# A change to a kernel

A Trainium2 kernel in raw Bass. Each change is traced through the code before it is run; then its result is given, and at the end why.

## The inputs

From the reference program:

~~~python
D_MODEL = 2048
BATCH = 1
SEQ = 256
DEPTH = 2
CHUNK = 64
Q_BLOCK = 128
N_MIXERS = 2
RMS_EPS = 1e-6
NEG_INF = -1e30
MLA_HEADS = 16
MLA_Q_RANK = 512
MLA_KV_RANK = 512
MLA_NOPE = 128
MLA_ROPE = 64
MLA_V = 128
MLA_QK = MLA_NOPE + MLA_ROPE
MLA_IN = MLA_Q_RANK + MLA_KV_RANK + MLA_ROPE
ROPE_THETA = 10000.0
FOX_HEADS = 16
FOX_HEAD_DIM = D_MODEL // FOX_HEADS
FOX_IN = 4 * D_MODEL + FOX_HEADS
PEER_HEADS = 8
PEER_N_KEYS = 128
PEER_N_EXPERTS = PEER_N_KEYS * PEER_N_KEYS
PEER_D_KEY = 256
PEER_D_HALF = PEER_D_KEY // 2
PEER_TOPK = 16
PEER_TOKEN_BLOCK = 128
kernel_name = 'hybrid_mla_fox_peer_streaming_encoder'
_drawn_inputs = setup_inputs
def setup_inputs(seed: int = 0) -> dict:
    key = jax.random.key(seed)
    ks = jax.random.split(key, 24)
    f32 = jnp.float32
    n_a = (DEPTH + N_MIXERS - 1) // N_MIXERS
    n_b = DEPTH // N_MIXERS
    def nrm(k, shape, scale):
        return jax.random.normal(k, shape, f32) * scale
    def gain(k, shape):
        return 1.0 + 0.02 * jax.random.normal(k, shape, f32)
    x = jax.random.normal(ks[0], (BATCH, SEQ, D_MODEL), f32)
    start = jax.random.randint(ks[1], (BATCH, 1), 0, 8 * SEQ, dtype=jnp.int32)
    positions = (start + jnp.arange(SEQ, dtype=jnp.int32)[None, :]).astype(jnp.int32)
    fox_b_f = jnp.linspace(1.0, 6.0, FOX_HEADS, dtype=f32)[None, :] + 0.1 * jax.random.normal(ks[15], (n_b, FOX_HEADS), f32)
    return {
        'x': x,
        'positions': positions,
        'norm_mix_g': gain(ks[2], (DEPTH, D_MODEL)),
        'norm_ffn_g': gain(ks[3], (DEPTH, D_MODEL)),
        'mla_w_in': nrm(ks[4], (n_a, D_MODEL, MLA_IN), D_MODEL ** -0.5),
        'mla_g_qa': gain(ks[5], (n_a, MLA_Q_RANK)),
        'mla_w_qb': nrm(ks[6], (n_a, MLA_Q_RANK, MLA_HEADS * MLA_QK), MLA_Q_RANK ** -0.5),
        'mla_g_kva': gain(ks[7], (n_a, MLA_KV_RANK)),
        'mla_w_kvb': nrm(ks[8], (n_a, MLA_KV_RANK, MLA_HEADS * (MLA_NOPE + MLA_V)), MLA_KV_RANK ** -0.5),
        'mla_g_q': gain(ks[9], (n_a, MLA_QK)),
        'mla_g_k': gain(ks[10], (n_a, MLA_QK)),
        'mla_w_o': nrm(ks[11], (n_a, MLA_HEADS * MLA_V, D_MODEL), (MLA_HEADS * MLA_V) ** -0.5),
        'fox_w_in': nrm(ks[12], (n_b, D_MODEL, FOX_IN), D_MODEL ** -0.5),
        'fox_b_f': fox_b_f,
        'fox_g_q': gain(ks[13], (n_b, FOX_HEAD_DIM)),
        'fox_g_k': gain(ks[14], (n_b, FOX_HEAD_DIM)),
        'fox_w_o': nrm(ks[16], (n_b, D_MODEL, D_MODEL), D_MODEL ** -0.5),
        'peer_w_q': nrm(ks[17], (DEPTH, D_MODEL, PEER_HEADS * PEER_D_KEY), D_MODEL ** -0.5),
        'peer_sub_keys': nrm(ks[18], (DEPTH, 2, PEER_N_KEYS, PEER_D_HALF), PEER_D_HALF ** -0.5),
        'peer_u': nrm(ks[19], (DEPTH, PEER_N_EXPERTS, D_MODEL), D_MODEL ** -0.5),
        'peer_v': nrm(ks[20], (DEPTH, PEER_N_EXPERTS, D_MODEL), PEER_HEADS ** -0.5),
    }
def setup_inputs(seed=0):
    import zlib
    import numpy as np
    out = dict(_drawn_inputs(seed))
    spreads = {}
    factors = {'mla_g_qa': 2.809, 'mla_g_q': 2.806, 'mla_g_k': 2.916, 'fox_g_q': 5.53, 'fox_g_k': 5.787}
    for name, (base, spread) in spreads.items():
        noise = np.random.default_rng([zlib.crc32(name.encode()), seed]).standard_normal(out[name].shape)
        drawn = base * np.exp(spread * noise) if base else spread * noise
        out[name] = jnp.asarray(drawn.astype(out[name].dtype))
    for name, factor in factors.items():
        out[name] = (out[name] * factor).astype(out[name].dtype)
    return out
~~~

## The kernel

This version passes the check below. Parts that the changes do not touch are left out, as marked.

~~~python
from contextlib import ExitStack
import numpy as np
import concourse.bass as bass
from concourse import mybir
ALU = mybir.AluOpType
ACT = mybir.ActivationFunctionType
AX_X = mybir.AxisListType.X
F32 = mybir.dt.float32
I32 = mybir.dt.int32
U32 = mybir.dt.uint32
F32R = mybir.dt.float32r
P = 128
NB = 2
T = NB * P
D = 2048
KC = D // P
# ... lines 17 to 23 left out
NOPE, ROPE, VDIM = 128, 64, 128
HALF = ROPE // 2
# ... lines 26 to 28 left out
PHEADS, KEYS, TOPK = 8, 128, 16
# ... lines 30 to 46 left out
STAGES = 4
MIX_AT = 1
# ... lines 49 to 53 left out
FFN_AT = 95
# ... lines 55 to 63 left out
class Events:
    def __init__(self, sem, n):
        self.sem, self.n = sem, n
    def credit(self, eng):
        eng.sem_inc(self.sem, self.n)
    def at(self, turn, event):
        return (turn + 1) * self.n + event + 1
    def done(self, eng, turn, event, back=0):
        eng.wait_ge(self.sem, self.at(turn, event) - back)
    def turn_before(self, eng, turn, event=None):
        eng.wait_ge(self.sem, self.at(turn, self.n - 1 if event is None else event) - self.n)
class Chain:
    def __init__(self, eng, sem):
        self.eng, self.sem, self.base, self.n = eng, sem, 0, 0
    def step(self, ins):
        ins.then_inc(self.sem, 1)
        self.n += 1
# ... lines 81 to 84 left out
        self.base, self.n = self.outer + i * per, 0
    def leave(self, turns):
        assert self.n == self.per, (self.n, self.per)
        self.base, self.n = self.outer + turns * self.per, 0
def rows_view(w):
    return w.rearrange("(k p) n -> p k n", p=P)
def hybrid_encoder(nc, x, positions, norm_mix_g, norm_ffn_g, mla_w_in, mla_g_qa, mla_w_qb, mla_g_kva,
                   mla_w_kvb, mla_g_q, mla_g_k, mla_w_o, fox_w_in, fox_b_f, fox_g_q, fox_g_k, fox_w_o,
                   peer_w_q, peer_sub_keys, peer_u, peer_v, inv_freq, out):
    with ExitStack() as ctx:
        def sb(name, shape, dt=F32):
            return ctx.enter_context(nc.sbuf_tensor(name, shape, dt))
# ... lines 97 to 101 left out
        def sem(name):
            return ctx.enter_context(nc.semaphore(name))
        resid = sb("resid", [P, NB, D])
        normed, normed_at = sb_and_place("normed", [P, NB, D])
        normedT, normedT_at = sb_and_place("normedT", [P, KC, T])
        share, share_at = sb_and_place("share", [P, NB * D])
        attnT = share[:, :].rearrange("p (k t) -> p k t", k=KC)
        wbuf, wbuf_at = sb_and_place("wbuf", [P, 2, KC, TILE])
        w_low = parts_over("w_low", wbuf_at, [KC, TILE])
        w_high = parts_over("w_high", wbuf_at + 4 * KC * TILE, [KC, TILE])
        x_high = parts_over("x_high", normedT_at, [KC, T])
        other = parts_over("other", normed_at, [KC, T])
        attn_lows = parts_over("attn_lows", share_at, [KC, T])
        room, room_at = sb_and_place("room", [P, 2 * RING * D])
        u_ring = room[:, 0:RING * D].rearrange("p (r d) -> p r d", r=RING)
        v_ring = room[:, RING * D:2 * RING * D].rearrange("p (r d) -> p r d", r=RING)
        taken = [0]
        def area(n, **dims):
            a = room[:, taken[0]:taken[0] + n]
            taken[0] += n
            if dims:
# ... lines 123 to 129 stand in the diff
        raw_k = area(NB * TILE, b=NB)
        raw_v = area(NB * TILE, b=NB)
        qn = area(NB * TILE, b=NB)
        kn = area(NB * TILE, b=NB)
        gate = area(NB * TILE, b=NB)
        qT = area(4 * T, h=4)
        kT = area(4 * T, h=4)
        qropeT = area(T)
        kropeT = area(T)
        masked = area(2 * T, r=2)
        probs = area(2 * T, r=2)
        probsT = area(2 * T, r=2, k=NB)
        og = area(2 * P, r=2)
        tmp_a = area(NB * 2 * ROPE, b=NB, h=2)
        tmp_b = area(NB * 2 * ROPE, b=NB, h=2)
        cqT = area(RC * T, c=RC)
        ckvT = area(RC * T, c=RC)
        rope_w = area(KC * ROPE, k=KC)
        rope_low = parts_over("rope_low", room_at + 4 * (taken[0] - KC * ROPE), [KC, ROPE])
        rope_high = parts_over("rope_high", room_at + 4 * taken[0], [KC, ROPE])
        taken[0] += KC * ROPE
        assert taken[0] <= 2 * RING * D
        scores = share[:, 0:D]
# ... lines 153 to 166 stand in the diff
        w_forget = trig[:, :].rearrange("p (k n) -> p k n", k=KC)
        g_qa, g_kva = share[:, 0:Q_RANK], share[:, Q_RANK:Q_RANK + KV_RANK]
        keys_n = share[:, 1024:1024 + 4 * P].rearrange("p (m d) -> p m d", m=4)
        ang = share[:, 1536:1536 + 4 * T // 4].rearrange("p (m b f) -> p m b f", m=4, b=NB)
        g_cols = sb("g_cols", [P, 4])
        g_qrope = sb("g_qrope", [P, ROPE])
        g_krope = sb("g_krope", [P, ROPE])
        b_f = sb("b_f", [P, HEADS])
        k_rot = sb("k_rot", [P, NB, ROPE])
        fl = k_rot[:, :, :].rearrange("p b r -> p (b r)")[:, 0:6 * HEADS].rearrange("p (m h) -> p m h", m=6)
        keysT = sb("keysT", [P, 4, KEYS])
        stat = sb("stat", [P, 96])
        n_sum, n_root, n_inv = stat[:, 0:2], stat[:, 2:4], stat[:, 4:6]
        h_sum, h_root, h_inv = stat[:, 8:16], stat[:, 16:24], stat[:, 24:32]
        row_max, neg_max, row_sum, inv_sum = (stat[:, 32 + 8 * i:40 + 8 * i] for i in range(4))
        rope_sum = stat[:, 64:66]
# ... lines 183 to 188 stand in the diff
        pick2 = work_flat[:, 0:2 * KEYS].rearrange("p (c n) -> p c n", c=2)
        cand2 = work_flat[:, 2 * KEYS:4 * KEYS]
        onehot = work
        top_s = sb("top_s", [P, 2, TOPK])
        top_i = sb("top_i", [P, 2, TOPK], U32)
        top_if = sb("top_if", [P, 2, TOPK])
        cand = sb("cand", [P, TOPK * TOPK])
        best = sb("best", [P, TOPK])
        best_pos = sb("best_pos", [P, TOPK], U32)
        pair = sb("pair", [P, 2, TOPK], U32)
        pair_f = sb("pair_f", [P, 2 * TOPK])
        key_f = sb("key_f", [P, 2 * TOPK])
        soft = sb("soft", [P, 4])
        soft_e = sb("soft_e", [P, TOPK])
        gates = sb("gates", [P, 2, TOPK])
        index = sb("index", [P, 2, TOPK], U32)
        dots = sb("dots", [P, RING])
        acts = sb("acts", [P, 2, RING])
        diag = sb("diag", [P, RING, P])
        pq_tile = wbuf[:, :, :, :].rearrange("p h k n -> p (h k n)").rearrange("p (r k n) -> p r k n", r=PQ_TILES, k=KC)
        stage = wbuf[:, 0].rearrange("p k n -> p (k n)").rearrange("p (s c n) -> p s c n", s=STAGES, c=4)
# ... lines 210 to 226 left out
        b_attnT = normedT[:, :, :].rearrange("p k t -> p (k t)")[:, KC * P:2 * KC * P].rearrange(
            "p (k t) -> p k t", k=KC)
        psum = ctx.enter_context(nc.psum_tensor("psum", [P, 8, TILE], F32))
# ... lines 230 to 240 left out
        gains_loaded = sem("gains_loaded")
        held = {e: sem(f"held_{e}") for e in ("pool", "dve", "act")}
        dve_steps, act_steps = sem("dve_steps"), sem("act_steps")
        w_full = [sem(f"w_full{i}") for i in range(2)]
        w_used = [sem(f"w_used{i}") for i in range(2)]
# ... lines 246 to 251 stand in the diff
                             "rope_done"))
        unit_high, unit_low, unit_used = sem("unit_high"), sem("unit_low"), sem("unit_used")
        forget_loaded = sem("forget_loaded")
        stage_full = [sem(f"stage_full{r}") for r in range(STAGES)]
        stage_used = sem("stage_used")
        bn_root, bn_done, bt_full, bt_done = (sem(n) for n in ("bn_root", "bn_done", "bt_full", "bt_done"))
# ... lines 258 to 260 left out
        s_full, s_masked, s_neg, s_exp, pt_full, pt_done, o_full, og_done, ot_full, ot_done = (
            sem(n) for n in ("s_full", "s_masked", "s_neg", "s_exp", "pt_full", "pt_done", "o_full", "og_done",
                             "ot_full", "ot_done"))
# ... lines 264 to 289 left out
        class Attn:
            def __init__(self, layer, nh, tiles, w0, g0):
# ... lines 292 to 297 left out
                def ev(name, n):
                    return Events(sem(f"{name}{layer}"), n)
# ... lines 300 to 312 left out
                self.ot_done = ev("ot_done", nj)
            def turn(self, n0, g, t):
                return (n0 + t) % 2, (n0 + t) // 2 + (self.tiles // 2) * g
            def w(self, g, t):
                return self.turn(self.w0, g, t)
            def g(self, g, t):
                return self.turn(self.g0, g, t)
        W_MLA = 0
# ... lines 321 to 324 left out
        G_MLA = G_IN + 2
        G_O0 = G_MLA + 2 * 8
        mla = Attn(0, 2, 2, W_MLA, G_MLA)
        S_O, G_O = (S_O0,), (G_O0,)
        def stage_of(job, m):
            n = LOADS * job + m
# ... lines 331 to 338 stand in the diff
            return after(job, M_IN + 8 * i + 7)
        def out_summed(job, w):
            return after(job, M_OUT + OUT_LOADS.index((w, 7)))
        def pq_summed(job, w):
            return after(job, M_PQ + 8 * w + 7)
# ... lines 344 to 351 left out
            return half, number + i
        def quarter(tile, q, n=TILE):
# ... lines 354 to 359 stand in the diff
        @block.sync
        def _(sp):
            def load_tile(half, number, parts):
                sp.wait_ge(w_used[half], number + 1)
                assert len(parts) == 4
                for dst, src in parts:
                    sp.dma_start(dst, src).then_inc(w_full[half], 16)
            def quarters(half, w, cols, n):
# ... lines 368 to 378 stand in the diff
                        if q < 3:
                            sp.wait_ge(unit_used, 3 * (n + 2 * i - 1) + q + 1)
                        else:
                            half, number = psum_tile_before(n, i)
                            sp.wait_ge(g_full[half], 2 * number + 2)
                    sp.dma_start(values(q, width), w[:, 4 * q:4 * q + 4, cols]).then_inc(unit_full[q], 16)
            def all_used(n):
                half, number = psum_tile(n)
                sp.wait_ge(g_full[half], 2 * number + 2)
            def halves_used(n):
                for half in range(2):
                    sp.wait_ge(w_used[half], n // 2 + 1)
            def small_operands():
                count = 0
# ... lines 393 to 399 stand in the diff
                    (g_cols[:, 3:4], fox_g_k.rearrange("o p -> p o")),
                    (g_qrope[:, :], mla_g_q[0:1, NOPE:MLA_QK].broadcast_to([P, ROPE])),
                    (g_krope[:, :], mla_g_k[0:1, NOPE:MLA_QK].broadcast_to([P, ROPE])),
                    (g_qa[:, :], mla_g_qa.broadcast_to([P, Q_RANK])),
                    (g_kva[:, :], mla_g_kva.broadcast_to([P, KV_RANK])),
                    (b_f[:, :], fox_b_f.broadcast_to([P, HEADS])),
                    (keys_n[:, :, :], peer_sub_keys.rearrange("l c n d -> n (l c) d")),
                ):
                    sp.dma_start(dst, src).then_inc(small_loaded, 16)
# ... lines 409 to 411 left out
            sp.dma_start(rope_w, w_in[:, :, Q_RANK + KV_RANK:Q_RANK + KV_RANK + ROPE]).then_inc(rope_loaded, 16)
# ... lines 413 to 418 left out
            with sp.Fori(0, mla.groups) as g:
                for t, (w, n) in enumerate(((w_qb, 2 * MLA_QK), (w_kvb, 2 * (NOPE + VDIM)))):
                    half, number = mla.w(g, t)
                    load_tile(half, number, quarters(half, w, bass.ds(g * n, n), n))
            halves_used(W_PQ0)
            w = rows_view(mla_w_o[0])
# ... lines 425 to 432 stand in the diff
                r = h % PQ_TILES
                if h >= PQ_TILES:
                    sp.wait_ge(queried, h - PQ_TILES + 1)
                for q in range(4):
                    sp.dma_start(pq_tile[:, r, 4 * q:4 * q + 4, :],
                                 w[:, 4 * q:4 * q + 4, h * 2 * P:(h + 1) * 2 * P]).then_inc(pq_full[r], 16)
            fw = rows_view(fox_w_in[0])
            sp.wait_ge(o_added, 1)
            sp.dma_start(w_forget, fw[:, :, 4 * D:4 * D + HEADS]).then_inc(forget_loaded, 16)
            sp.wait_ge(queried, PHEADS - 2)
            def staged(job, m):
                n = LOADS * job + m
# ... lines 445 to 467 stand in the diff
            for b in range(NB):
                sp.wait_ge(peer_added, NB + b + 1)
                sp.dma_start(out[0, b * P:(b + 1) * P, :], resid[:, b, :]).then_inc(stored, 16)
            sp.wait_ge(stored, 16 * NB)
        @block.gpsimd
        def _(pool):
# ... lines 474 to 477 left out
            made(pool.memset(ident[:, :], 0.0))
# ... lines 479 to 484 left out
            made(pool.affine_select(out=ident[:, :], in_=ident[:, :], compare_op=ALU.not_equal, fill=1.0,
# ... lines 486 to 536 left out
        def _(pe):
            for s in (*w_used,):
                pe.sem_inc(s, 1)
            def transpose(dst, src, k=P):
                return pe.transpose(dst, src, ident[0:k, 0:k])
            def block_transposes(p, b):
                pe.wait_ge(norm_done, 2 * p + b + 1)
                for q in range(4):
                    if b and p % 2:
                        pe.wait_ge(ht_done, 8 * p + q + 1)
                    bank = q if p % 2 else 4 * b + q
                    for c in range(4):
# ... lines 549 to 554 stand in the diff
                pe.wait_ge(ht_low, 8 * (p // 2 + 1))
            def split_gemm(n, i, width, high, low, chunks_ready=None, steps=()):
                gh, gn = psum_tile_at(n, i)
                for q in range(4):
# ... lines 559 to 561 left out
                    for b in range(NB):
                        if q == 0:
                            pe.wait_ge(evac[gh], 2 * gn + b + 1)
                        for c in range(4):
                            k = 4 * q + c
                            rows = slice(b * P, (b + 1) * P)
                            dst = gbank(gh, b)[:, 0:width]
                            pe.matmul(dst, high[:, k, rows], w_high[:, k, 0:width], start=k == 0, stop=False)
                            pe.matmul(dst, high[:, k, rows], w_low[:, k, 0:width], start=False, stop=False)
                            last = pe.matmul(dst, low[:, k, rows], w_high[:, k, 0:width],
                                             start=False, stop=k == KC - 1)
# ... lines 573 to 578 left out
            def used(wh):
                pe.sem_inc(w_used[wh], 1)
# ... lines 581 to 683 left out
            def release(g, t):
                (wh, wn), (gh, gn) = mla.w(g, t), mla.g(g, t)
                pe.wait_ge(g_full[gh], 2 * gn + 2)
                pe.sem_inc(w_used[wh], 1)
# ... lines 688 to 728 left out
            def match(h):
                pe.wait_ge(query_full, 2 * h + 2)
                pe.sem_inc(queried, 1)
# ... lines 732 to 738 left out
            def first_head():
                def first_queries(b):
                    pe.wait_ge(ht_done, 8 + 4 * (b + 1))
                    for c in range(2):
                        for k in range(KC):
                            last = pe.matmul(psum[:, 4 + c, b * P:(b + 1) * P], pq_tile[:, 0, k, c * P:(c + 1) * P],
                                             normedT[:, k, b * P:(b + 1) * P], start=k == 0, stop=k == KC - 1)
                        last.then_inc(first_query, 1)
                def first_matches(b):
                    pe.wait_ge(first_copied, 2 * (b + 1))
                    for c in range(2):
# ... lines 750 to 757 stand in the diff
                first_queries(1)
                pe.wait_ge(first_query, 4)
                pe.sem_inc(queried, 1)
                pe.sem_inc(query_full, 2)
                first_matches(1)
            def accumulate(n):
# ... lines 764 to 769 left out
                pe.wait_ge(v_full[r], 16 * (n // RING + 1))
                for q in range(PE_BANKS):
# ... lines 772 to 787 stand in the diff
                        last = transpose(psum[:, 3 + q, c * P:(c + 1) * P], normed[:, b, k * P:(k + 1) * P])
                    last.then_inc(bt_full, 1)
            def forget(b, q):
# ... lines 791 to 793 left out
                for k in range(4 * q, 4 * q + 4):
                    last = pe.matmul(psum[:, 7, 0:HEADS], b_xT[:, k, :], w_forget[:, k, :],
                                     start=k == 0, stop=k == KC - 1)
# ... lines 797 to 804 left out
            def gemm_eighth(job, m, e, bank, src):
                r, turn = stage_of(job, m)
                pe.wait_ge(stage_full[r], 16 * (turn + 1))
# ... lines 808 to 812 left out
                last.then_inc(stage_used, 1)
# ... lines 814 to 841 left out
            def probs_turned(b, h):
# ... lines 843 to 845 left out
                pe.wait_ge(ot_done, max(HEADS * b + h // GHEADS * GHEADS, number - 2))
# ... lines 847 to 859 left out
            def out_turned(b, h):
                number = HEADS * b + h
                pe.wait_ge(og_done, number + 1)
                pe.wait_ge(ot_done, number)
                pe.wait_ge(pt_done, number + (2 if h % GHEADS < GHEADS - 1 else 1))
                transpose(psum[:, 7, T:T + P], b_og[:, :]).then_inc(ot_full, 1)
            def out_eighth(b, half, e):
# ... lines 867 to 871 left out
                pe.wait_ge(ot_done, HEADS * b + 2 * e + 2)
                gemm_eighth(b, M_OUT + OUT_LOADS.index((half, e)), e, OUT_BANKS[half], b_attnT)
            def pq_eighth(b, half, e):
# ... lines 875 to 878 left out
                gemm_eighth(b, M_PQ + 8 * half + e, e, 3, b_xT)
# ... lines 880 to 888 left out
            def pq_scores(b, i):
# ... lines 890 to 893 left out
                for c in range(4):
                    last = pe.matmul(psum[:, 6, c * KEYS:(c + 1) * KEYS], b_qT[:, c, :], keysT[:, 2 + c % 2, :],
# ... lines 896 to 901 stand in the diff
                    forget(b, at - IN_AT)
                if at == IN_AT + 7:
# ... lines 904 to 932 left out
            def peer():
                first_head()
                for n in range(UNITS * SLOTS):
# ... lines 936 to 941 left out
                        if s == MATCH_AT:
                            match(h)
# ... lines 944 to 949 stand in the diff
            rope_transposes()
            latent()
            mla_groups()
            out_projection(mla)
            peer()
        @block.scalar
        def _(act):
            chain = Chain(act, act_steps)
            for s in evac:
                act.sem_inc(s, 2)
# ... lines 960 to 1045 left out
            def attention_steps(at, g, between=None):
# ... lines 1047 to 1061 left out
                def out_copy(j):
                    h, b = at.jobs[j]
                    at.o_full.done(act, g, j)
                    act.sem_inc(held["act"], 1)
                    nc.scalar.activation(attnT[:, bass.ds(at.nh * g + h, 1), b * P:(b + 1) * P], o_bank(j % 2).unsqueeze(1),
                                         ACT.Copy).then_inc(at.ot_done.sem, 1)
# ... lines 1068 to 1132 left out
            def first_head():
# ... lines 1134 to 1140 left out
                act.sem_inc(query_done, 2)
# ... lines 1142 to 1163 left out
            def b_copies(b, ffn, quads):
                for q in quads:
                    act.wait_ge(bt_full, 8 * b + 4 * ffn + q + 1)
# ... lines 1167 to 1174 left out
            def in_copy(b, i):
                g, t = i // 4, i % 4
                act.wait_ge(stage_used, in_summed(b, i))
# ... lines 1178 to 1220 left out
            def out_copy(b, h):
                act.wait_ge(ot_full, HEADS * b + h + 1)
                nc.scalar.activation(b_attnT[:, h, :], psum[:, 7, T:T + P], ACT.Copy).then_inc(ot_done, 1)
            def pq_copy(b, half):
                act.wait_ge(stage_used, pq_summed(b, half))
# ... lines 1226 to 1236 left out
            def job(b, at):
# ... lines 1238 to 1302 left out
            for m in range(2):
                last = nc.scalar.activation(ang[:, 2 + m], ang[:, m], ACT.Sin)
# ... lines 1305 to 1307 left out
            out_projection(mla)
# ... lines 1309 to 1311 left out
        def _(dve):
            V = nc.vector
            chain = Chain(dve, dve_steps)
            def step(ins):
                chain.step(ins)
            def hold():
                dve.sem_inc(held["dve"], 1)
# ... lines 1319 to 1328 stand in the diff
                step(V.tensor_scalar(ang[:, 1], ang[:, 1], ROUND_MAGIC, None, ALU.subtract))
                for part in (PI_A, PI_B, PI_C):
                    chain.settle()
                    step(V.scalar_tensor_tensor(out=ang[:, 0], in0=ang[:, 1], scalar=-part, in1=ang[:, 0],
                                                op0=ALU.mult, op1=ALU.add))
                chain.settle()
                step(V.tensor_scalar(ang[:, 0], ang[:, 0], PI_SAFE, -PI_SAFE, ALU.min, ALU.max))
                chain.settle()
                step(V.scalar_tensor_tensor(out=ang[:, 1], in0=ang[:, 0], scalar=-1.0, in1=ang[:, 0],
                                            op0=ALU.mult, op1=ALU.max))
                chain.settle()
                V.tensor_scalar(ang[:, 1], ang[:, 1], -1.0, TWO_PI / 4, ALU.mult, ALU.add).then_inc(angles_ready, 1)
                step(V.tensor_scalar(g_cols[:, 0:1], g_cols[:, 0:1], MLA_QK ** -0.5, None, ALU.mult))
                step(V.tensor_scalar(g_cols[:, 2:3], g_cols[:, 2:3], HD ** -0.5, None, ALU.mult))
                step(V.tensor_scalar(g_qrope[:, :], g_qrope[:, :], MLA_QK ** -0.5, None, ALU.mult))
                dve.wait_ge(trig_ready, 1)
                step(V.tensor_scalar(sin2[:, :, 0:HALF], ang[:, 2], -1.0, None, ALU.mult))
                step(V.tensor_copy(sin2[:, :, HALF:ROPE], ang[:, 2]))
                step(V.tensor_copy(cos2[:, :, 0:HALF], ang[:, 3]))
                step(V.tensor_copy(cos2[:, :, HALF:ROPE], ang[:, 3]))
                chain.settle()
            def norm(p):
                for b in range(NB):
# ... lines 1352 to 1360 stand in the diff
                        for q in range(4):
                            dve.wait_ge(ht_done, 8 * p + 4 * b + q + 1)
                            chunks, rows = slice(4 * q, 4 * q + 4), slice(b * P, (b + 1) * P)
                            V.tensor_tensor(other[:, chunks, rows],
                                            psum[:, 4 * b + q, :].rearrange("p (k t) -> p k t", k=4),
                                            x_high[:, chunks, rows], ALU.subtract).then_inc(ht_low, 1)
            def sum_squares(src, junk, dst):
                return V.tensor_tensor_reduce(junk, src, src, 1.0, 0.0, ALU.mult, ALU.add, dst)
            def rotate(dst, src, b, heads, ta, tb):
                def over_heads(a):
                    return a.unsqueeze(1).broadcast_to([P, heads, a.shape[-1]])
                step(V.tensor_tensor(ta, src, over_heads(cos2[:, b, :]), ALU.mult))
                step(V.tensor_tensor(tb[:, :, 0:HALF], src[:, :, HALF:ROPE], over_heads(sin2[:, b, 0:HALF]), ALU.mult))
                step(V.tensor_tensor(tb[:, :, HALF:ROPE], src[:, :, 0:HALF], over_heads(sin2[:, b, HALF:ROPE]), ALU.mult))
                chain.settle()
                return V.tensor_tensor(dst, ta, tb, ALU.add)
            def latent():
# ... lines 1378 to 1387 left out
                for t, (raw, g) in enumerate(((raw_q, g_qa), (raw_k, g_kva))):
# ... lines 1389 to 1395 left out
                    for b in range(NB):
                        V.scalar_tensor_tensor(out=(qn, kn)[t][:, b, :], in0=raw[:, b, :],
                                               scalar=l_inv[:, 2 * t + b:2 * t + b + 1], in1=g[:, :],
                                               op0=ALU.mult, op1=ALU.mult).then_inc(lat_norm, 1)
            def head_norms(at, g, kind, part=None):
# ... lines 1401 to 1430 left out
                for b in range(NB):
                    def per_head(n):
                        return inv[:, b * nh:(b + 1) * nh].unsqueeze(2).broadcast_to([P, nh, n])
                    if at.fox:
                        V.tensor_tensor(dst[:, b, :].rearrange("p (h d) -> p h d", h=nh),
                                        raw[:, b, :].rearrange("p (h d) -> p h d", h=nh), per_head(P),
                                        ALU.mult).then_inc(at.qk_norm.sem, 1)
# ... lines 1438 to 1448 left out
                    else:
                        src = raw[:, b, :].rearrange("p (h d) -> p h d", h=nh)
                        step(V.tensor_tensor(nope, src[:, :, 0:NOPE], per_head(NOPE), ALU.mult))
                        V.tensor_tensor(rope, k_rot[:, b, :].unsqueeze(1).broadcast_to([P, nh, ROPE]),
                                        per_head(ROPE), ALU.mult).then_inc(at.qk_norm.sem, 1)
            def attention(at, g, between=None):
                nj = len(at.jobs)
                mask = mask_fox if at.fox else mask_mla
                def mask_and_max(j):
# ... lines 1458 to 1465 left out
                    V.tensor_scalar(neg_max[:, j:j + 1], row_max[:, j:j + 1], -1.0, None,
                                    ALU.mult).then_inc(at.negated.sem, 1)
                def scale(j):
                    h, b = at.jobs[j]
                    rows = probs[:, j % 2, 0:(b + 1) * P]
# ... lines 1471 to 1473 left out
                    V.tensor_scalar(rows, rows, inv_sum[:, j:j + 1], None, ALU.mult).then_inc(at.scaled.sem, 1)
# ... lines 1475 to 1481 left out
            def groups(at):
# ... lines 1483 to 1499 left out
            def add_projection(at):
                for c in range(4):
                    dve.wait_ge(attn_high, 4 * at.layer + c + 1)
# ... lines 1503 to 1515 left out
                dve.sem_inc(o_added, 1)
            def choose(number, part):
                layer, b, p = number // (NB * PHEADS), number // PHEADS % NB, number % 2
# ... lines 1519 to 1524 left out
                if part == 0:
# ... lines 1526 to 1538 left out
                    if number < PHEADS:
                        dve.sem_inc(pick_used, 1)
# ... lines 1541 to 1543 left out
                if part == 1:
# ... lines 1545 to 1559 left out
                    V.tensor_scalar(soft[:, 0:1], best[:, 0:1], -1.0, None, ALU.mult).then_inc(best_ready, 1)
                if part == 2:
# ... lines 1562 to 1584 left out
                    V.tensor_scalar(gates[:, p, :], soft_e[:, :], soft[:, 2:3], None, ALU.mult).then_inc(gate_ready, 1)
            def dot(n):
# ... lines 1587 to 1590 left out
                V.tensor_tensor_reduce(u_ring[:, r, :], u_ring[:, r, :], normed[:, b, :], 1.0, 0.0,
                                       ALU.mult, ALU.add, dots[:, r:r + 1]).then_inc(dot_done, 1)
            def axpy(n):
# ... lines 1594 to 1598 left out
                V.scalar_tensor_tensor(out=resid[:, b, PE_COLS:D], in0=v_ring[:, r, PE_COLS:D],
                                       scalar=acts[:, 1, r:r + 1], in1=resid[:, b, PE_COLS:D],
                                       op0=ALU.mult, op1=ALU.add).then_inc(axpy_done, 1)
# ... lines 1602 to 1604 left out
                dve.wait_ge(axpy_done, (window + 1) * WINDOW)
                V.tensor_tensor(resid[:, b, 0:PE_COLS], psum[:, 0:PE_BANKS, :].rearrange("p q n -> p (q n)"),
                                resid[:, b, 0:PE_COLS], ALU.add).then_inc(peer_added, 1)
# ... lines 1608 to 1622 stand in the diff
                chain.settle()
                step(V.tensor_scalar(fl[:, 2, :], fl[:, 0, :], 0.0, None, ALU.min))
                V.scalar_tensor_tensor(out=fl[:, 1, :], in0=fl[:, 0, :], scalar=-1.0, in1=fl[:, 0, :],
                                       op0=ALU.mult, op1=ALU.max).then_inc(forget_in, 1)
# ... lines 1627 to 1630 left out
            def decays(b):
                dve.wait_ge(decay_full, b + 1)
                V.tensor_scalar(decayT[0:HEADS, b * P:(b + 1) * P], psum[0:HEADS, 7, 0:P], -1.0, None,
                                ALU.mult).then_inc(decay_ready, 1)
# ... lines 1635 to 1643 left out
            def qk_norm(b, g, kind):
# ... lines 1645 to 1648 left out
                V.tensor_tensor(src, src, h_inv[:, 0:GHEADS].unsqueeze(2).broadcast_to([P, GHEADS, P]),
                                ALU.mult).then_inc(qk_normed, 1)
            def mask_and_max(b, h):
# ... lines 1652 to 1657 left out
                V.tensor_scalar(neg_max[:, c:c + 1], row_max[:, c:c + 1], -1.0, None, ALU.mult).then_inc(s_neg, 1)
            def gated(b, h):
# ... lines 1660 to 1665 left out
                V.scalar_tensor_tensor(out=b_og, in0=psum[:, 5, 0:P], scalar=inv_sum[:, c:c + 1],
                                       in1=b_gate[b][:, j * P:(j + 1) * P],
                                       op0=ALU.mult, op1=ALU.mult).then_inc(og_done, 1)
            def out_add(b, half):
                dve.wait_ge(stage_used, out_summed(b, half))
# ... lines 1671 to 1674 left out
            def job(b, at):
# ... lines 1676 to 1743 left out
~~~

## The check

Each version is built for the chip and then run in the instruction-level simulator with its race detector on. The run must end, and the outputs must be finite and agree with the reference within bounds. A version can fail by a data race, a semaphore race, a deadlock, NaN or inf, wrong values, a read of memory that it has not written, or a refusal by the build. The simulator fills memory that was never written with NaN and refuses most reads of bytes that still belong to an earlier tile. The race detector takes semaphore waits and drains, with what follows from them, as order. Queue order serves between TensorE's matmuls and transposes, except in the row-tile case below; on another engine it does not order a compute instruction's write after an earlier compute instruction's read, whatever the distance. It also counts as data races, when nothing orders them, two engines on one PSUM bank and 32-partition quadrant, reads included; two matmuls from different row tiles of one tiling mode into one bank and quadrant; and two Pool instructions in which different Q7 cores both read or both write the same 16 partitions, the cores being counted from each operand's start partition. A wait on an engine's compute instruction covers its earlier compute instructions. Most reads of SBUF or PSUM bytes last written under another tensor's name are refused, padding included.

## Change 1, to the kernel above

~~~diff
--- before.py
+++ after.py
@@ -123,7 +123,6 @@
                 names = list(dims)
                 a = a.rearrange(f"p ({' '.join(names)} rest) -> p {' '.join(names)} rest", **dims)
             return a
-        gain_row = area(D)
         squares = area(NB * D, b=NB)
         taken[0] = 0
         raw_q = area(NB * TILE, b=NB)
@@ -153,14 +152,13 @@
         peer_qT = share[:, D:D + 2 * T].rearrange("p (c t) -> p c t", c=2)
         scores_ahead = share[:, D:2 * D]
         ident = sb("ident", [P, P])
+        gains = sb("gains", [P, P])
         mask_mla = sb("mask_mla", [P, T])
         decayT = mask_mla
         mask_fox = sb("mask_fox", [P, T])
         upto = sb("upto", [P, T])
         iota = sb("iota", [P, TOPK])
-        inv_row = sb("inv_row", [P, HALF])
         pos_i = sb("pos_i", [P, NB], I32)
-        pos_f = sb("pos_f", [P, NB])
         trig = sb("trig", [P, 2 * NB * ROPE])
         cos2 = trig[:, 0:NB * ROPE].rearrange("p (b r) -> p b r", b=NB)
         sin2 = trig[:, NB * ROPE:2 * NB * ROPE].rearrange("p (b r) -> p b r", b=NB)
@@ -183,6 +181,7 @@
         l_sum, l_root, l_inv = stat[:, 68:72], stat[:, 72:76], stat[:, 76:80]
         k_sum, k_root, k_inv = stat[:, 80:84], stat[:, 84:88], stat[:, 88:92]
         pick = sb("pick", [P, 2, KEYS])
+        inv_row, pos_f = pick[:, 0, 0:HALF], pick[:, 1, 0:NB]
         work = sb("work", [P, 2 * TOPK, TOPK])
         work_flat = work[:, :, :].rearrange("p a b -> p (a b)")
         pick_flat = pick[:, :, :].rearrange("p c n -> p (c n)")
@@ -246,6 +245,7 @@
         g_full = [sem(f"g_full{i}") for i in range(2)]
         evac = [sem(f"evac{i}") for i in range(2)]
         norm_root, norm_done = sem("norm_root"), sem("norm_done")
+        gain_full = sem("gain_full")
         unit_full = [sem(f"unit_full{q}") for q in range(4)]
         rope_loaded, rope_split, rope_split2, rope_full, rope_out, rope_turned, rope_done = (
             sem(n) for n in ("rope_loaded", "rope_split", "rope_split2", "rope_full", "rope_out", "rope_turned",
@@ -331,8 +331,8 @@
             return n % STAGES, n // STAGES
         def wide(r):
             return stage[:, r].rearrange("p c n -> p (c n)").rearrange("p (c n) -> p c n", c=2)
-        M_MIX, M_IN, M_OUT, M_FFN, M_PQ = 0, 1, 65, 81, 82
-        LOADS = 98
+        M_IN, M_OUT, M_PQ = 0, 64, 80
+        LOADS = 96
         def after(job, m):
             return LOADS * job + m + 1
         def in_summed(job, i):
@@ -354,6 +354,8 @@
             return tile[:, 4 * q:4 * q + 4, 0:n]
         def values(q, n=TILE):
             return wbuf[:, 0, 4 * q:4 * q + 4, 0:n]
+        def gain_bank(p):
+            return psum[:, 4:8, :] if p < 2 else psum[:, 3:7, :]
         N_CONST = 9
         N_SMALL = 13
         block = ctx.enter_context(nc.Block())
@@ -368,11 +370,11 @@
                 step = w.shape[1] // 4
                 return [(wbuf[:, half, q * step:(q + 1) * step, 0:n], w[:, q * step:(q + 1) * step, cols])
                         for q in range(4)]
-            def load_gains(p, g):
-                sp.dma_start(gain_row, g.broadcast_to([P, D])).then_inc(gains_loaded, 16)
             for b in range(NB):
                 sp.dma_start(resid[:, b, :], x[0, b * P:(b + 1) * P, :]).then_inc(x_loaded[b], 16)
-            load_gains(0, norm_mix_g[0:1, :])
+            for i, g in enumerate((norm_mix_g, norm_ffn_g)):
+                sp.dma_start(gains[2 * KC * i:2 * KC * (i + 1), :],
+                             g.rearrange("l (k d) -> (l k) d", d=P)).then_inc(gains_loaded, 16)
             def load_quarters(n, i, w, cols, width=TILE, free=False):
                 for q in range(4):
                     if not free:
@@ -393,7 +395,7 @@
                 for dst, src in (
                     (pos_i[:, 0:1], positions[0:1, 0:P].rearrange("o p -> p o")),
                     (pos_i[:, 1:2], positions[0:1, P:T].rearrange("o p -> p o")),
-                    (inv_row[:, :], inv_freq.broadcast_to([P, HALF])),
+                    (inv_row, inv_freq.broadcast_to([P, HALF])),
                     (g_cols[:, 0:1], mla_g_q[0:1, 0:NOPE].rearrange("o p -> p o")),
                     (g_cols[:, 1:2], mla_g_k[0:1, 0:NOPE].rearrange("o p -> p o")),
                     (g_cols[:, 2:3], fox_g_q.rearrange("o p -> p o")),
@@ -425,8 +427,6 @@
             with sp.Fori(0, 2) as i:
                 for t in range(2):
                     load_quarters(S_O0 + t, i, w, bass.ds(i * 2 * TILE + t * TILE, TILE))
-            mla.ot_done.done(sp, mla.groups - 1, mla.ot_done.n - 1)
-            load_gains(1, norm_ffn_g[0:1, :])
             all_used(S_O0 + 3)
             w = rows_view(peer_w_q[0])
             for h in range(PHEADS):
@@ -445,23 +445,17 @@
                 if n >= STAGES:
                     sp.wait_ge(stage_used, n - STAGES + 1)
                 return n % STAGES
-            def stage_gain(job, m, g):
-                r = staged(job, m)
-                sp.dma_start(stage[:, r].rearrange("p c n -> p (c n)"),
-                             g.broadcast_to([P, D])).then_inc(stage_full[r], 16)
             def stage_wide(job, m, w, e, c0):
                 r = staged(job, m)
                 sp.dma_start(wide(r), w[:, 2 * e:2 * e + 2, c0:c0 + WIDE]).then_inc(stage_full[r], 16)
             ow, qw = rows_view(fox_w_o[0]), rows_view(peer_w_q[1])
             for job in range(NB):
-                stage_gain(job, M_MIX, norm_mix_g[1:2, :])
                 for g in range(2):
                     for t in range(4):
                         for e in range(8):
                             stage_wide(job, M_IN + 32 * g + 8 * t + e, fw, e, t * D + g * WIDE)
                 for m, (half, e) in enumerate(OUT_LOADS):
                     stage_wide(job, M_OUT + m, ow, e, half * WIDE)
-                stage_gain(job, M_FFN, norm_ffn_g[1:2, :])
                 for half in range(2):
                     for e in range(8):
                         stage_wide(job, M_PQ + 8 * half + e, qw, e, half * WIDE)
@@ -549,6 +543,16 @@
                         k = 4 * q + c
                         last = transpose(psum[:, bank, c * P:(c + 1) * P], normed[:, b, k * P:(k + 1) * P])
                     last.then_inc(ht_full, 1)
+            def gain_rows(p):
+                layer, ffn = ((0, 0), (0, 1), (1, 0), (1, 1), (1, 0), (1, 1))[p]
+                if p == 0:
+                    pe.wait_ge(gains_loaded, 32)
+                rows = gain_bank(p).rearrange("p q n -> p (q n)")
+                for k in range(KC):
+                    row = KC * (2 * ffn + layer) + k
+                    last = pe.matmul(rows[:, k * P:(k + 1) * P], ident[0:4 * KC, row:row + 1].broadcast_to([4 * KC, P]),
+                                     gains[0:4 * KC, :], start=True, stop=True)
+                last.then_inc(gain_full, 1)
             def norm_transposes(p):
                 for b in range(NB):
                     block_transposes(p, b)
@@ -750,8 +754,10 @@
                         last = pe.matmul(psum[:, 6 + b, c * KEYS:(c + 1) * KEYS], peer_qT[:, c, b * P:(b + 1) * P],
                                          keysT[:, c, :], start=True, stop=True)
                     last.then_inc(match_full if b else first_match, 1)
+                gain_rows(1)
                 block_transposes(1, 0)
                 pe.wait_ge(pq_full[0], 64)
+                pe.wait_ge(norm_done, 4)
                 first_queries(0)
                 block_transposes(1, 1)
                 first_matches(0)
@@ -772,16 +778,18 @@
                     mm = pe.matmul(psum[:, q, :], diag[:, r, :], v_ring[:, r, q * TILE:(q + 1) * TILE],
                                    start=at == 0, stop=at == WINDOW - 1, skip_group_check=True)
                 mm.then_inc(mm_done, 1)
-            def b_transposes(b, ffn, quads):
-                pe.wait_ge(bn_done, 2 * b + ffn + 1)
-                if not ffn and quads[0] == 0:
+            def b_gain_rows(b, ffn):
+                if not ffn:
                     if b == 0:
                         pe.wait_ge(match_done, PHEADS)
                     else:
                         pe.wait_ge(pq_evac, 2 * b)
                         pe.wait_ge(score_done, 4 * b)
-                if ffn and quads[0] == 0:
+                else:
                     pe.wait_ge(out_added, 2 * (b + 1))
+                gain_rows(2 + 2 * b + ffn)
+            def b_transposes(b, ffn, quads):
+                pe.wait_ge(bn_done, 2 * b + ffn + 1)
                 for q in quads:
                     for c in range(4):
                         k = 4 * q + c
@@ -896,6 +904,10 @@
                                      start=True, stop=True)
                 last.then_inc(score_full, 1)
             def job(b, at):
+                if at == MIX_AT:
+                    b_gain_rows(b, 0)
+                if at == FFN_AT:
+                    b_gain_rows(b, 1)
                 if MIX_AT + 2 <= at < MIX_AT + 4:
                     b_transposes(b, 0, range(2 * (at - MIX_AT - 2), 2 * (at - MIX_AT - 1)))
                 if IN_AT <= at < IN_AT + 4:
@@ -944,6 +956,7 @@
                     if window in (1, 2):
                         job(window - 1, at)
             pe.wait_ge(consts_made, N_CONST)
+            gain_rows(0)
             norm_transposes(0)
             rope_keys()
             sub_keys()
@@ -1319,10 +1332,10 @@
             def angles():
                 dve.wait_ge(small_loaded, 16 * N_SMALL)
                 dve.wait_ge(consts_made, N_CONST)
-                step(V.tensor_copy(pos_f[:, :], pos_i[:, :]))
+                step(V.tensor_copy(pos_f, pos_i[:, :]))
                 chain.settle()
                 for b in range(NB):
-                    step(V.tensor_scalar(ang[:, 0, b, :], inv_row[:, :], pos_f[:, b:b + 1], None, ALU.mult))
+                    step(V.tensor_scalar(ang[:, 0, b, :], inv_row, pos_f[:, b:b + 1], None, ALU.mult))
                 chain.settle()
                 step(V.tensor_scalar(ang[:, 1], ang[:, 0], 1.0 / TWO_PI, ROUND_MAGIC, ALU.mult, ALU.add))
                 chain.settle()
@@ -1352,9 +1365,10 @@
                     dve.wait_ge(norm_root, 2 * p + b + 1)
                     step(V.reciprocal(n_inv[:, b:b + 1], n_root[:, b:b + 1]))
                     chain.settle()
-                    dve.wait_ge(gains_loaded, 16 * (p + 1))
+                    dve.wait_ge(gain_full, p + 1)
                     V.scalar_tensor_tensor(out=normed[:, b, :], in0=resid[:, b, :], scalar=n_inv[:, b:b + 1],
-                                           in1=gain_row, op0=ALU.mult, op1=ALU.mult).then_inc(norm_done, 1)
+                                           in1=gain_bank(p).rearrange("p q n -> p (q n)"),
+                                           op0=ALU.mult, op1=ALU.mult).then_inc(norm_done, 1)
                 if p % 2 == 0:
                     dve.wait_ge(ht_full, 8 * (p + 1))
                     for b in range(NB):
@@ -1608,15 +1622,11 @@
             def b_norm(b, ffn):
                 dve.wait_ge(bn_root, 2 * b + ffn + 1)
                 step(V.reciprocal(n_inv[:, b:b + 1], n_root[:, b:b + 1]))
-                m = M_FFN if ffn else M_MIX
-                r, turn = stage_of(b, m)
-                dve.wait_ge(stage_full[r], 16 * (turn + 1))
+                dve.wait_ge(gain_full, 3 + 2 * b + ffn)
                 chain.settle()
                 V.scalar_tensor_tensor(out=normed[:, b, :], in0=resid[:, b, :], scalar=n_inv[:, b:b + 1],
-                                       in1=stage[:, r].rearrange("p c n -> p (c n)"),
+                                       in1=gain_bank(2).rearrange("p q n -> p (q n)"),
                                        op0=ALU.mult, op1=ALU.mult).then_inc(bn_done, 1)
-                dve.wait_ge(bn_done, 2 * b + ffn + 1)
-                dve.sem_inc(stage_used, 1)
             def forget_sums(b):
                 dve.wait_ge(forget_full, b + 1)
                 step(V.tensor_tensor(fl[:, 0, :], psum[:, 7, 0:HEADS], b_f[:, :], ALU.add))
~~~

### Trace

1. The diff, in order.
- `gain_row` leaves `room`, so `squares` moves from floats 2048:6144 to 0:4096.
- `gains` [128,128] is added. `inv_row` and `pos_f` become views of `pick`.
- Semaphore `gain_full` is added.
- `M_MIX` and `M_FFN` go. `M_IN, M_OUT, M_PQ` = 0, 64, 80 and `LOADS` = 96.
- `gain_bank(p)` is PSUM banks 4-7 for p<2, else banks 3-6.
- SP makes two loads into `gains`; `load_gains`, `stage_gain` and the wait on `mla.ot_done` go.
- PE gains `gain_rows(p)`, a `norm_done` 4 wait in `first_head`, and `b_gain_rows` at slots 1 and 95, which takes over the waits of `b_transposes` except the one on `bn_done`.
- DVE waits on `gain_full` and reads PSUM. `b_norm` loses its `bn_done` wait and its `stage_used` increment.

2. Is the right gain row produced? `g.rearrange("l (k d) -> (l k) d", d=P)` turns [2,2048] into [32,128]. `norm_mix_g` fills partitions 0:32 and `norm_ffn_g` 32:64. `row = KC * (2 * ffn + layer) + k` gives 0..15 for p=0, 32..47 for p=1, 16..31 for p=2 and 4, and 48..63 for p=3 and 5. The product sums ident[j,row]*gains[j,d] over j in 0:64, which is gains[row,d] on all 128 outputs. Partitions 64:128 of `gains` are never written, but both operands stop at `4 * KC` = 64, so no NaN enters.

3. Are the operands legal? The stationary operand has partitions in dim 0 and a step-0 free dim of 128. The Trainium skill limits column step for fast weight load, which excludes fp32, and zero lies within its range anyway. Each output is 128 fp32 inside one bank, and `start=True, stop=True` leaves no group open. The DVE instruction has `resid` in SBUF and one tensor input in PSUM, which the PSUM page allows; its scalar is a pointer. Reading four banks in one instruction is allowed too.

4. Are `ident` and `gains` present? `pe.wait_ge(consts_made, N_CONST)` precedes `gain_rows(0)`, and `gains_loaded` 32 is the full count of two DMAs of 16. Later calls come after it on the same queue.

5. Counts. Each call raises `gain_full` once, on its last matmul. DVE waits 1 and 2 in `norm`, then `3 + 2 * b + ffn` = 3, 4, 5, 6, against calls p=2..5 numbered `2 + 2 * b + ffn`. They agree, and PE alone increments.

6. Banks at p=0. DVE reads 4-7 for b=0, then b=1. `block_transposes(0,0)` waits `norm_done` 1 and writes 0-3, while DVE may still read 4-7; those are disjoint. `block_transposes(0,1)` writes 4-7 after `norm_done` 2, when both reads are over.

7. Banks at p=1. `block_transposes(1,0)` writes 0-3. `first_queries(0)` writes 4 and 5 for b=0, and without more it could land while DVE reads 4-7 for b=1. The new `pe.wait_ge(norm_done, 4)` closes that. Matches in 6 and 7 follow it.

8. What frees 4-7 before `gain_rows(1)`? It has no wait of its own and directly follows `out_projection(mla)` on PE. The attention reads end before that projection can have its inputs, since those come from `attnT`, which `out_copy` fills from `o_bank`. Whether projection tiles sit in 4-7 is decided by `gbank`, whose definition is left out. Four banks (two halves, two blocks) are needed for it, and if they are 0-3 the write is clear of `add_projection`. This stays the largest open point; no printed line shows a conflict.

9. Banks at p=2..5. Accumulation uses 0 to PE_BANKS-1. `b_transposes` already used `3 + q` = 3..6, the same banks as the gains. The old guards (`match_done` 8; `pq_evac` 2 with `score_done` 4; `out_added` 2(b+1)) are now issued before the gain matmuls, and PE queue order carries them to the transposes. The transposes still wait `bn_done`, so the DVE read ends first.

10. Can moving the guards two slots earlier deadlock? For b=0 at window 1 slot 1, the matches belong to window 0. For b=1 at window 2 slot 1, the scores belong to job 0, which runs only in window 1. At slot 95 PE waits for DVE's `out_add`, which the FFN norm needs first anyway. DVE's `b_norm` now waits for PE to reach slot 1 or 95; the DVE job table is left out. No printed line makes PE's arrival depend on that norm.

11. Staging. Job 0 takes loads 0..63, 64..79, 80..95; job 1 starts at 96. SP issues 64+16+16 = 96 per job. With the gain loads gone, DVE's `sem_inc(stage_used, 1)` must go too, and it does: load 4 waits `stage_used` 1, load 191 waits 188, all from `gemm_eighth`.

12. The removed `dve.wait_ge(bn_done, ...)`: who relied on it? The STT reads `n_inv` and `resid` and writes `normed`. `out_add` rewrites `resid` only after `stage_used` from gemms that follow the transposes, hence `bn_done`. The FFN reciprocal waits `bn_root`, after that addition. DVE dots of layer 1 need gathered rows whose index descends from the transposed FFN norm. Each is ordered without the removed wait.

13. `squares` at 0:4096 now overlays `raw_q`, `raw_k`, `raw_v` and `qn`. At p=0 it precedes `norm_root`, then the norm, PE and the latent products. At p=1 it follows the projection's additions, after all attention. Gathers into `u_ring` need indices from the p=1 norm. The dropped `ot_done` wait guarded only `gain_row`.

14. `pick` views: `inv_row` is written by DMA under `small_loaded`, `pos_f` by DVE, then `chain.settle()`, and both are read in `angles`. Head scores enter `pick` much later, after DVE's norm. All accesses carry the name `pick`.

15. Space, with TILE 512 and RING assumed 4: big tiles 4*16384 + 65536 + 65536 = 196608 B. The printed small tiles after the change add 16152 B, giving 212760, or about 212832 with 32-byte rounding of the tiny ones. The limit is 212992. It fits narrowly; tensors in omitted lines could matter, and moving `inv_row` and `pos_f` takes back 136 B unrounded.

16. Weighing: values, counts and printed orders hold. The riskiest access is the gain write into 4-7 at p=1, closed afterwards by `pe.wait_ge(norm_done, 4)` and beforehand only by the projection's dependencies plus the unseen `gbank`. The narrow space sum is second. The forecast is a pass.

Verdict before the run: it passes the check (chance of passing: 77 in 100).

### Result

The version passed the check. It also gave the right result on a Trainium2 chip.

## Why change 1 passed

A near version was refused by the build:

~~~text
AssertionError: ran out of SBUF while allocating tensor diag (dt.float32[128, 4, 128]); need 2048B, have 1888B (base=227456, top=229344)
  line 1752, in kernel: hybrid_encoder(nc, *args, out)
  line 207, in hybrid_encoder: diag = sb("diag", [P, RING, P])
  line 96, in sb: return ctx.enter_context(nc.sbuf_tensor(name, shape, dt))
~~~

From that version to this one:

~~~diff
--- before.py
+++ after.py
@@ -159,7 +159,5 @@
         upto = sb("upto", [P, T])
         iota = sb("iota", [P, TOPK])
-        inv_row = sb("inv_row", [P, HALF])
         pos_i = sb("pos_i", [P, NB], I32)
-        pos_f = sb("pos_f", [P, NB])
         trig = sb("trig", [P, 2 * NB * ROPE])
         cos2 = trig[:, 0:NB * ROPE].rearrange("p (b r) -> p b r", b=NB)
@@ -184,4 +182,5 @@
         k_sum, k_root, k_inv = stat[:, 80:84], stat[:, 84:88], stat[:, 88:92]
         pick = sb("pick", [P, 2, KEYS])
+        inv_row, pos_f = pick[:, 0, 0:HALF], pick[:, 1, 0:NB]
         work = sb("work", [P, 2 * TOPK, TOPK])
         work_flat = work[:, :, :].rearrange("p a b -> p (a b)")
@@ -397,5 +396,5 @@
                     (pos_i[:, 0:1], positions[0:1, 0:P].rearrange("o p -> p o")),
                     (pos_i[:, 1:2], positions[0:1, P:T].rearrange("o p -> p o")),
-                    (inv_row[:, :], inv_freq.broadcast_to([P, HALF])),
+                    (inv_row, inv_freq.broadcast_to([P, HALF])),
                     (g_cols[:, 0:1], mla_g_q[0:1, 0:NOPE].rearrange("o p -> p o")),
                     (g_cols[:, 1:2], mla_g_k[0:1, 0:NOPE].rearrange("o p -> p o")),
@@ -1334,8 +1333,8 @@
                 dve.wait_ge(small_loaded, 16 * N_SMALL)
                 dve.wait_ge(consts_made, N_CONST)
-                step(V.tensor_copy(pos_f[:, :], pos_i[:, :]))
+                step(V.tensor_copy(pos_f, pos_i[:, :]))
                 chain.settle()
                 for b in range(NB):
-                    step(V.tensor_scalar(ang[:, 0, b, :], inv_row[:, :], pos_f[:, b:b + 1], None, ALU.mult))
+                    step(V.tensor_scalar(ang[:, 0, b, :], inv_row, pos_f[:, b:b + 1], None, ALU.mult))
                 chain.settle()
                 step(V.tensor_scalar(ang[:, 1], ang[:, 0], 1.0 / TWO_PI, ROUND_MAGIC, ALU.mult, ALU.add))
~~~

Space is the tightest place. The change adds `gains = sb("gains", [P, P])`, 512 B per partition, and deleting `gain_row` returns nothing, since it was only a view inside `room`. In the near version `inv_row` and `pos_f` were still tensors of their own, and `diag` found 1888 B where it needs 2048: 160 B short.

The line `inv_row, pos_f = pick[:, 0, 0:HALF], pick[:, 1, 0:NB]` gives that back. `inv_row` took 32 floats, 128 B. `pos_f` took 2 floats, 8 B, or 32 B if padded to 32, which the figures suggest. 128 + 32 = 160, so the base drops from 227456 to 227296, and 227296 + 2048 = 229344, exactly the top. The deciding rule comes from the message: a tensor must fit between base and top.

The sharing is sound by lifetime. The loads into `inv_row` count on `small_loaded`, and `angles` waits `16 * N_SMALL`. `pos_f` is written by `step(V.tensor_copy(pos_f, pos_i[:, :]))` and settled before it is read. Both values are dead once the first `ang` products are made. The head scores, the likely next content of `pick`, come much later; those writing lines are left out. The two views do not overlap, and every access carries the name `pick`.

The trace in hindsight. Step 15 decided it, with step 14 for the lifetime. Step 15's parts recount correctly (196608 + 16152; 212832 rounded), and the message's `[128, 4, 128]` confirms the assumed RING of 4. Its "The limit is 212992" with that total implies 160 B to spare, which is false: the near version's figures leave 0 B after `diag`. At least that much lies in what the printed tensors and the assumed limit miss. Its "136 B unrounded" is right, but 136 would not have covered the 160 missing; the padding did. Step 16 put space second, behind the PSUM write. Step 8 rested on the left-out `gbank`, step 10 on the left-out DVE job table. The pass settles both for the simulator, and the chip run gave the right result.

To carry over. When a change adds an SBUF tensor to a nearly full kernel, add up the padded bytes and do not count a removed view inside a larger tensor as space returned. For small tensors moved into another one, check that their last read comes before the host's first write.
